# A change to a kernel

A Trainium2 kernel in raw Bass. Each change is traced through the code before it is run; then its result is given, and at the end why.

## The inputs

From the reference program:

~~~python
D_MODEL = 1024
BATCH = 1
SEQ = 512
DEPTH = 1
DEC_BATCH = 8
DEC_SEQ = 4
PAST_LEN = 2048
PAGE_SIZE = 128
HEAD_DIM = 64
ATTN_WIDTH = D_MODEL // 2
N_HEADS = ATTN_WIDTH // HEAD_DIM
CONV_WIDTH = D_MODEL - ATTN_WIDTH
CONV_K = 3
MIX_WIDTH = ATTN_WIDTH + CONV_WIDTH
IN_COLS = 3 * ATTN_WIDTH + 3 * CONV_WIDTH
BRANCHES = ((128, 1), (512, 4), (2048, 16))
W_MAX = 2048
Q_BLOCK = 128
ROPE_THETA = 10000.0
N_EXPERTS = 64
TOP_K = 8
N_GROUPS = 8
TOPK_GROUPS = 4
D_EXPERT = D_MODEL // 4
D_SHARED = D_EXPERT
ROUTED_SCALE = 2.5
MOE_BLOCK = 128
EPS = 1e-6
kernel_name = 'hymba_dilated_conv_moe_step'
_drawn_inputs = setup_inputs
def setup_inputs(seed: int = 0) -> dict:
    key = jax.random.key(seed)
    ks = jax.random.split(key, 24)
    def nrm(k, shape, scale):
        return jax.random.normal(k, shape, jnp.float32) * scale
    d = D_MODEL
    buf = min(W_MAX, PAST_LEN)
    return {
        'x_prompt': nrm(ks[0], (BATCH, SEQ, d), 1.0),
        'x_sample': nrm(ks[1], (DEC_BATCH, DEC_SEQ, d), 1.0),
        'c_prompt': nrm(ks[2], (BATCH, d), 1.0),
        'c_sample': nrm(ks[3], (DEC_BATCH, d), 1.0),
        'cache_k': nrm(ks[4], (DEPTH, DEC_BATCH, buf, N_HEADS, HEAD_DIM), 1.0),
        'cache_v': nrm(ks[5], (DEPTH, DEC_BATCH, buf, N_HEADS, HEAD_DIM), 1.0),
        'state_conv': nrm(ks[6], (DEPTH, DEC_BATCH, CONV_K - 1, CONV_WIDTH), 1.0),
        'w_ada': nrm(ks[7], (DEPTH, d, 6 * d), 0.5 * d ** -0.5),
        'b_ada': nrm(ks[8], (DEPTH, 6 * d), 0.02),
        'w_in': nrm(ks[9], (DEPTH, d, IN_COLS), d ** -0.5),
        'conv_w': nrm(ks[10], (DEPTH, CONV_K, CONV_WIDTH), CONV_K ** -0.5),
        'g_attn_out': 1.0 + nrm(ks[11], (DEPTH, ATTN_WIDTH), 0.02),
        'g_conv_out': 1.0 + nrm(ks[12], (DEPTH, CONV_WIDTH), 0.02),
        'w_out': nrm(ks[13], (DEPTH, MIX_WIDTH, d), MIX_WIDTH ** -0.5),
        'w_router': nrm(ks[14], (DEPTH, d, N_EXPERTS), d ** -0.5),
        'router_bias': nrm(ks[15], (DEPTH, N_EXPERTS), 0.01),
        'w_exp_gate': nrm(ks[16], (DEPTH, N_EXPERTS, d, D_EXPERT), d ** -0.5),
        'w_exp_up': nrm(ks[17], (DEPTH, N_EXPERTS, d, D_EXPERT), d ** -0.5),
        'w_exp_down': nrm(ks[18], (DEPTH, N_EXPERTS, D_EXPERT, d), D_EXPERT ** -0.5),
        'w_sh_gate': nrm(ks[19], (DEPTH, d, D_SHARED), d ** -0.5),
        'w_sh_up': nrm(ks[20], (DEPTH, d, D_SHARED), d ** -0.5),
        'w_sh_down': nrm(ks[21], (DEPTH, D_SHARED, d), D_SHARED ** -0.5),
        'g_final': 1.0 + nrm(ks[22], (d,), 0.02),
    }
def setup_inputs(seed=0):
    import zlib
    import numpy as np
    out = dict(_drawn_inputs(seed))
    spreads = {}
    factors = {'g_attn_out': 3.823, 'g_conv_out': 4.006, 'g_final': 2.812}
    for name, (base, spread) in spreads.items():
        noise = np.random.default_rng([zlib.crc32(name.encode()), seed]).standard_normal(out[name].shape)
        drawn = base * np.exp(spread * noise) if base else spread * noise
        out[name] = jnp.asarray(drawn.astype(out[name].dtype))
    for name, factor in factors.items():
        out[name] = (out[name] * factor).astype(out[name].dtype)
    return out
~~~

## The kernel

This version passes the check below. Parts that the changes do not touch are left out, as marked.

~~~python
import numpy as np
from contextlib import ExitStack
import concourse.bass as bass
from concourse import mybir
F32 = mybir.dt.float32
BF16 = mybir.dt.bfloat16
I32 = mybir.dt.int32
U32 = mybir.dt.uint32
ALU = mybir.AluOpType
ACT = mybir.ActivationFunctionType
AX = mybir.AxisListType
P = 128
D = 1024
KC = D // P
SEQ, DEC_B, DEC_T = 512, 8, 4
NS = DEC_B * DEC_T
NTOK = SEQ + NS
NPT = SEQ // P
NT = NPT + 1
HEADS, HD = 8, 64
W = HEADS * HD
WC = W // P
PAST, WIN = 2048, 512
WIN0 = PAST - WIN
SPARSE = WIN0 // 16
SK = WIN + 4 * SPARSE + NS
NE, TOPK, NGRP, GSZ = 64, 8, 8, 8
FE = 256
EPS = 1e-6
NADA, NIN = 12, 6
MAXB = (NTOK * TOPK + NE * (P - 1)) // P
TRIPS = -(-MAXB // 3)
OUTSIDE = 8192
BRANCHES = ((128, 1), (512, 4), (2048, 16))
C_ID, C_IOTA, C_BASE, C_TRI, C_ONE = 0, 128, 256, 384, 512
C_LOW, C_VALID, C_IP, C_TRIP, C_LP = 640, 704, 709, 710, 743
C_POW = C_LP + NT * 5
C_END = C_POW + 1
A_PM, A_PN = 0, 512
A_SM = 1024
A_SN = A_SM + 2 * SK
A_BD = A_SN + 2 * SK
A_SEL = A_BD + W
A_END = A_SEL + 2 * NS
def rows(t):
    return P if t < NPT else NS
def branch_count(dist):
    n = np.zeros(dist.shape, np.float32)
    for w, d in BRANCHES:
        n += (dist >= 0) & (dist <= w) & (dist % d == 0)
    return n
# ... lines 52 to 98 left out
def layer(nc, io):
    ctx = ExitStack()
    def sem(name):
        return ctx.enter_context(nc.semaphore(name))
    def keep(name, shape, dt=F32):
        return ctx.enter_context(nc.sbuf_tensor("sb_" + name, shape, dt))
    psum = ctx.enter_context(nc.psum_tensor("psum", [P, 8, 512], F32))
    mod_rows = nc.dram_tensor("mod_rows", (1 + DEC_B, 6 * D), F32, kind="Internal").ap()
    h_rows = nc.dram_tensor("h_rows", (NTOK, D), F32, kind="Internal").ap()
    expert_rows = nc.dram_tensor("expert_rows", (NTOK * TOPK, D), F32, kind="Internal").ap()
# ... lines 109 to 117 left out
    def store(eng, dst, src):
        n_stores[0] += 1
        return eng.dma_start(dst, src).then_inc(stored, 16)
    def bc_row(ap_row, n):
        return ap_row.broadcast_to([n, ap_row.shape[1]])
    def mod_sample(j):
        return mod_rows[1:1 + DEC_B, j * D:(j + 1) * D].unsqueeze(1).broadcast_to([DEC_B, DEC_T, D])
    def stage_1():
        st = ExitStack()
        def tmp(name, shape, dt=F32):
            return st.enter_context(nc.sbuf_tensor("sb_" + name, shape, dt))
# ... lines 129 to 167 left out
        with nc.Block() as block:
            @block.sync
            def _(sp):
                for n in range(NADA + NIN):
                    if n >= 4:
                        if n - 4 < NADA:
                            sp.wait_ge(w_used, n - 3)
                        else:
                            sp.wait_ge(proj, NT * (n - 3 - NADA))
                    src = (io["w_ada"][0][:, n * 512:(n + 1) * 512] if n < NADA else
                           io["w_in"][0][:, order[n - NADA] * W:(order[n - NADA] + 1) * W])
                    sp.dma_start(ring[:, n % 4], src.rearrange("(k p) n -> p k n", p=P)).then_inc(w_in[n % 4], 16)
                sp.wait_ge(qk_ok, 2 * NT)
                sp.wait_ge(v_ok, NT)
                for name, src in (("k", k_sb), ("v", v_sb)):
                    store(sp, io[name + "_prompt"].rearrange("a b (t p) h d -> p (a b t) (h d)", p=P), src[:, 0:NPT, :])
                    store(sp, io[name + "_sample"].rearrange("a b t h d -> (a b t) (h d)"), src[0:NS, NPT, :])
                sp.wait_ge(tail_sb, 1)
                store(sp, io["conv_prompt"].rearrange("a b t n -> (a b t) n"), tail_rows[0:2, :])
                store(sp, io["conv_sample"].rearrange("a b t n -> (a b t) n"), tail_rows[2:, :])
            @block.gpsimd
            def _(pool):
                pool.memset(v_sb[:, NPT, :], 0.0).then_inc(pads, 1)
                pool.memset(up[:, :, 0:2], 0.0).then_inc(pads, 1)
                pool.dma_start(rope[:, :, :, :], io["rope"].rearrange("p (a t n) -> p a t n", a=2, t=NT)).then_inc(small_in, 16)
                pool.dma_start(state[:, :], io["state_conv"].rearrange("a b t n -> (a b t) n")).then_inc(small_in, 16)
                for j in range(3):
                    pool.dma_start(convw[:, j, :], io["conv_w"][0, j].rearrange("(c p) -> p c", p=P),
                                   allow_slow_non_contiguous=True).then_inc(small_in, 16)
                for j, g in enumerate(("g_attn_out", "g_conv_out")):
                    pool.dma_start(gains[:, j, :], io[g][0].rearrange("(c p) -> p c", p=P),
                                   allow_slow_non_contiguous=True).then_inc(small_in, 16)
                for ready, dst, src in ((ms_ok, ss[:, 0], ss[:, 1]), (cms_ok, conv_r, cs)):
                    pool.wait_ge(ready, 1)
                    for r, a, b in ((P, 0, NPT), (NS, NPT, NT)):
                        pool.tensor_tensor(dst[0:r, a:b], src[0:r, a:b], cst[0:r, C_POW:C_POW + 1].broadcast_to([r, b - a]), ALU.pow).then_inc(rs_ok, 1)
                pool.wait_ge(rs_ok, 4)
            @block.scalar
            def _(act):
                act.dma_start(c_sb[0:1, 0, :], io["c_prompt"]).then_inc(c_in, 16)
                act.dma_start(c_sb[1:, 0, :], io["c_sample"]).then_inc(c_in, 16)
                act.dma_start(cst[:, :], io["cst"]).then_inc(cst_in, 16)
                act.dma_start(xh[:, 0:NPT, :], io["x_prompt"][0].rearrange("(t p) n -> p t n", p=P)).then_inc(x_in, 16)
                act.dma_start(xh[0:NS, NPT, :], io["x_sample"].rearrange("b t n -> (b t) n")).then_inc(x_in, 16)
                act.dma_start(mod, bc_row(io["b_ada"], 1 + DEC_B)).then_inc(bias_in, 16)
                act.wait_ge(c_in, 32)
                act.activation(c_sb[:, 1, :], c_sb[:, 0, :], ACT.Exp, scale=-1.0).then_inc(c_exp, 1)
                for n in range(NADA):
                    act.wait_ge(mod_ok, n + 1)
                    act.dma_start(mod_rows[:, n * 512:(n + 1) * 512], mod[:, n * 512:(n + 1) * 512]).then_inc(mod_out, 16)
                    if n == 3:
                        act.wait_ge(mod_out, 64)
                        for j, dst in ((0, bc_shift), (1, bc_scale)):
                            act.dma_start(dst[:, 0, :], bc_row(mod_rows[0:1, j * D:(j + 1) * D], P)).then_inc(bc_in, 16)
                            act.dma_start(dst[0:NS, 1, :], mod_sample(j)).then_inc(bc_in, 16)
                for t in range(NT):
                    act.wait_ge(hT_ps, 2 * t + 1)
                    act.copy(hT[:, 0:4, t * P:t * P + rows(t)],
                             psum[:, 3 + (2 * t) % 4, :].rearrange("p (k n) -> p k n", k=4)[:, :, 0:rows(t)]).then_inc(hT_a, 1)
                act.wait_ge(pads, 1)
                for t in range(NT):
                    act.wait_ge(proj, 2 * NT + t + 1)
                    act.copy(v_sb[0:rows(t), t, :], psum[0:rows(t), (2 * NT + t) % 3, :]).then_inc(v_ok, 1)
                for m in range(WC):
                    act.wait_ge(cmm, m + 1)
                    act.copy(hcT[:, m, 0:SEQ], psum[:, 3 + m % 2, :])
                    act.copy(hcT[:, m, SEQ:], psum[:, 5 + m % 2, 0:NS]).then_inc(hc_ok, 1)
                act.wait_ge(small_in, 7 * 16)
                for m in range(WC):
                    act.wait_ge(gcb_ok, WC + m + 1)
                    act.activation(hcT[:, m, :], convT[:, m, :], ACT.Square).then_inc(sq_ok, 1)
                    act.activation(convg[:, m, :], convT[:, m, :], ACT.Copy, scale=gains[:, 1, m:m + 1]).then_inc(sq_ok, 1)
                act.wait_ge(mod_out, NADA * 16)
            @block.vector
            def _(v):
                n_step = [0]
                def step(ins):
                    n_step[0] += 1
                    ins.then_inc(v_step, 1)
                def settle():
                    v.wait_ge(v_step, n_step[0])
# ... lines 249 to 265 left out
                settle()
                v.sem_inc(ms_ok, 1)
                v.wait_ge(bias_in, 16)
                for n in range(NADA):
# ... lines 270 to 292 left out
                for j, dst in ((0, q_sb), (1, k_sb)):
                    for t in range(NT):
# ... lines 295 to 309 left out
                        settle()
                        v.sem_inc(qk_ok, 1)
                v.wait_ge(pads, 2)
                v.wait_ge(st_ok, 1)
                for m in range(WC):
# ... lines 315 to 321 left out
                    settle()
                    v.sem_inc(gcb_ok, 1)
                    cp = convT[:, m, 0:SEQ]
                    cq = convT[:, m, SEQ:].rearrange("p (b t) -> p b t", b=DEC_B)
                    for j in range(3):
                        wj = convw[:, j, m:m + 1]
                        if j == 0:
                            step(v.tensor_scalar(cp, up[:, m, 0:SEQ], wj, None, ALU.mult))
                            step(v.tensor_scalar(cq, uss[:, :, 0:DEC_T], wj, None, ALU.mult))
                        else:
                            settle()
                            step(v.scalar_tensor_tensor(cp, up[:, m, j:j + SEQ], wj, cp, ALU.mult, ALU.add))
# ... lines 334 to 336 left out
                settle()
                v.sem_inc(tail_ok, 1)
                for m in range(WC):
                    v.wait_ge(cmm, 2 * WC + m + 1)
# ... lines 341 to 343 left out
                    settle()
                    v.sem_inc(gcb_ok, 1)
                v.wait_ge(tail_ps, 1)
                v.tensor_copy(tail_rows[:, :], psum[0:18, 0, :]).then_inc(tail_sb, 1)
# ... lines 348 to 350 left out
                settle()
                v.sem_inc(cms_ok, 1)
            @block.tensor
            def _(pe):
# ... lines 355 to 385 left out
                for j in range(3):
                    n = NADA + j
                    pe.wait_ge(w_in[n % 4], 16 * (n // 4 + 1))
                    for t in range(NT):
# ... lines 390 to 393 left out
                        if i >= 3:
                            if i - 3 < 2 * NT:
                                pe.wait_ge(qk_ok, i - 2)
                            else:
                                pe.wait_ge(v_ok, i - 2 - 2 * NT)
                        for k in range(KC):
# ... lines 400 to 402 left out
                for j in range(3):
                    n = NADA + 3 + j
                    pe.wait_ge(w_in[n % 4], 16 * (n // 4 + 1))
                    for m in range(WC):
                        i = j * WC + m
                        if i >= 2:
                            if i - 2 < WC:
                                pe.wait_ge(hc_ok, i - 1)
                            else:
                                pe.wait_ge(gcb_ok, i - 1 - WC)
                        for k in range(KC):
# ... lines 414 to 431 left out
    def load_expert(eng, dst, gate, up_, down, signal):
        gu = dst[:, 0:KC * 2 * FE].rearrange("p (k n) -> p k n", k=KC)
        eng.dma_start(gu[:, :, 0:FE], gate.rearrange("(k p) n -> p k n", p=P)).then_inc(signal, 16)
        eng.dma_start(gu[:, :, FE:], up_.rearrange("(k p) n -> p k n", p=P)).then_inc(signal, 16)
        eng.dma_start(dst[:, KC * 2 * FE:].rearrange("p (k n) -> p k n", k=2),
                      down.rearrange("(k p) n -> p k n", p=P)).then_inc(signal, 16)
    def stage_2():
        st = ExitStack()
        def tmp(name, shape, dt=F32):
            return st.enter_context(nc.sbuf_tensor("sb_" + name, shape, dt))
# ... lines 442 to 475 left out
        def load_cache(eng, dst, cache, b, signal):
            c = cache[0, b].rearrange("r h d -> r (h d)")
            eng.dma_start(dst[:, 0:4, :], c[WIN0:, :].rearrange("(p t) n -> p t n", t=4)).then_inc(signal, 16)
            eng.dma_start(dst[0:SPARSE, 4:8, :],
                          c[0:WIN0, :].rearrange("(j s) n -> j s n", s=16)[:, 0:4, :]).then_inc(signal, 16)
        with nc.Block() as block:
            @block.sync
            def _(sp):
                sp.dma_start(masks[:, :], io["masks"]).then_inc(masks_in, 16)
                def key(b):
                    if b >= 2:
                        sp.wait_ge(ssc, 4 * (b - 1))
                    load_cache(sp, kring[:, b % 2], io["cache_k"], b, k_in[b % 2])
                def value(b):
                    if b >= 4:
                        sp.wait_ge(spv, b - 3)
                    load_cache(sp, vring[:, b % 4], io["cache_v"], b, v_in[b % 4])
                for b in range(4):
                    if b == 1:
                        sp.wait_ge(stored, 6 * 16)
                    key(b)
                    value(b)
                for b in (4, 6):
                    key(b)
                    key(b + 1)
                    value(b)
                    value(b + 1)
                sp.wait_ge(ssc, 4 * DEC_B)
                sp.dma_start(wout, io["w_out"][0].rearrange("(k p) n -> p k n", p=P)).then_inc(wout_in, 16)
                sp.wait_ge(spv, 6)
                load_expert(sp, shared, io["w_sh_gate"][0], io["w_sh_up"][0], io["w_sh_down"][0], shared_in)
            @block.gpsimd
            def _(pool):
                pool.memset(qz[:, :, :, :], 0.0).then_inc(zeroed, 1)
                pool.memset(spT[:, 8, :], 0.0).then_inc(zeroed, 1)
            @block.scalar
            def _(act):
                for i in range(2 * WC):
                    act.wait_ge(turn_ps, i + 1)
                    act.copy((qT, kT)[i % 2][:, i // 2, :], psum[:, 4 + i % 2, :]).then_inc(turn_ok, 1)
                N = NPT * HEADS
                for n in range(N + 2):
                    if n < N:
                        act.wait_ge(sc_read, n + 1)
                        w = (n // HEADS + 1) * P
                        act.activation(probs[:, n % 3, 0:w], probs[:, n % 3, 0:w], ACT.Exp,
                                       bias=nmax[:, n:n + 1], scale=-1.0).then_inc(exp_ok, 1)
                    m = n - 2
                    if m >= 0:
                        act.wait_ge(pT_ps, m + 1)
                        if m >= 2:
                            act.wait_ge(pv, m - 1)
                        w = (m // HEADS + 1) * P
                        act.copy(pT[:, m % 2, 0:w], psum[:, 4 + m % 2, 0:w]).then_inc(pT_ok, 1)
                for g in range(2):
                    for e in range(16 * g, 16 * g + 16):
                        act.wait_ge(kt_ps, e + 1)
                        if e >= 2:
                            act.wait_ge(ssc, e - 1)
                        act.copy(KTs[:, e % 2, 0:WIN], psum[:, e % 2, :]).then_inc(kt_a, 1)
                    act.wait_ge(ssc_read, g + 1)
                    act.activation(sp_[:, :], sp_[:, :], ACT.Exp, bias=snm[:, g, 2:3], scale=-1.0).then_inc(sexp, 1)
                    act.wait_ge(spt_ps, g + 1)
                    act.copy(spT[:, 0:4, :], psum[:, 0, :].rearrange("p (t n) -> p t n", t=4)).then_inc(spt_a, 1)
            @block.vector
            def _(v):
                n_step = [0]
                def step(ins):
                    n_step[0] += 1
                    ins.then_inc(v_step, 1)
                def settle():
                    v.wait_ge(v_step, n_step[0])
# ... lines 548 to 554 left out
                settle()
                v.sem_inc(new_ok, 1)
                v.wait_ge(masks_in, 16)
                N = NPT * HEADS
                def finish_tile(i):
                    v.wait_ge(pv, HEADS * (i + 1))
                    step(v.reciprocal(rden[:, i * HEADS:(i + 1) * HEADS], den[:, i * HEADS:(i + 1) * HEADS]))
                    settle()
                    v.tensor_tensor(attn[:, i, :].rearrange("p (h d) -> p h d", h=HEADS),
                                    psum[:, 6 + i % 2, :].rearrange("p (h d) -> p h d", h=HEADS),
                                    rden[:, i * HEADS:(i + 1) * HEADS].unsqueeze(2).broadcast_to([P, HEADS, HD]),
                                    ALU.mult).then_inc(pv_read, 1)
# ... lines 567 to 618 left out
            def _(pe):
# ... lines 620 to 632 left out
                N = NPT * HEADS
# ... lines 634 to 675 left out
                for g in range(2):
# ... lines 677 to 703 left out
                    for b in range(4 * g, 4 * g + 4):
                        lo = 32 * (b % 4)
                        pe.wait_ge(v_in[b % 4], 32 * (b // 4 + 1))
                        for t in range(9):
                            k = P if t < 4 or t == 8 else SPARSE
                            rhs = vring[0:k, b % 4, t, :] if t < 8 else v_sb[:, NPT, :]
                            last = pe.matmul(psum[lo:lo + 32, 6 + g, :], spT[0:k, t, lo:lo + 32], rhs,
                                             start=(t == 0), stop=(t == 8))
# ... lines 712 to 718 left out
    def stage_3():
        st = ExitStack()
        def tmp(name, shape, dt=F32):
            return st.enter_context(nc.sbuf_tensor("sb_" + name, shape, dt))
# ... lines 723 to 753 left out
        erun = [cf[:, 960 + 96 * n:960 + 96 * (n + 1)] for n in range(2)]
        nblk, cnt, first = (cf[:, 1152 + 64 * n:1152 + 64 * (n + 1)] for n in range(3))
        grp = cf[:, 1344:1384].rearrange("p (t g) -> p t g", t=NT)
        gok = cf[:, 1384:1424].rearrange("p (t g) -> p t g", t=NT)
        gneg = cf[:, 1424:1464].rearrange("p (t g) -> p t g", t=NT)
        top = cf[:, 1464:1504].rearrange("p (t g) -> p t g", t=NT)
        gsum, grec = cf[:, 1504:1509], cf[:, 1509:1514]
        blkf, tripf = cf[:, 1514:1515], cf[:, 1515:1516]
        maskb = cf[:, 1520:1520 + 160].bitcast(BF16).rearrange("p (t e) -> p t e", t=NT)
        trib = cf[:, 1680:1680 + 64].bitcast(BF16)
        oneb = cf[:, 1744:1744 + 64].bitcast(BF16)
        DN0 = 2 * NT
        names = ("x_in bc_in small_in ams rs an_ok aT_ps aT_ok prod_c prod_a tc_ok x2_ok ms h2_ok h2_ps h2_a h2_v logit "
                 "ex_ok zeroed mask_ok cnt_ps blk_ok tab_ps tab_ok table_ok consts_ok "
                 "sgu ssil shid sht shT  "
                 "list_mm list_ok oh_ok idx_ok xt_ps xt_a xt_v gu sil_ok hid_ok ht_ps ht_ok dn out_a out_v pick_ok go").split()
        s = {n: sem("s3_" + n) for n in names}
        h_out = [sem(f"s3_h_out{i}") for i in range(2)]
        w_in = [sem(f"s3_w{i}") for i in range(3)]
        gath = [sem(f"s3_gath{i}") for i in range(3)]
        scat = [sem(f"s3_scat{i}") for i in range(3)]
        v_step = sem("s3_v_step")
        def trips(eng):
            eng.wait_ge(s["tab_ok"], 1)
            return eng.value_load(tab[0:1, P:P + 1], min_val=0, max_val=TRIPS)
        def expert_of(eng, b):
            return eng.value_load(tab[0:1, bass.ds(b, 1)], min_val=0, max_val=NE - 1)
        def who(v, b, u):
            e = expert_of(v, b)
            v.tensor_tensor(blk[:, u, :].unsqueeze(2), gpos[:, :, bass.ds(e, 1)],
                            cst[:, bass.ds(b + C_BASE, 1)].unsqueeze(1).broadcast_to([P, NT, 1]), ALU.subtract).then_inc(s["blk_ok"], 1)
            v.tensor_copy(pick[:, u, :, :].unsqueeze(2), table[:, :, bass.ds(e, 1), :]).then_inc(s["pick_ok"], 1)
            v.wait_ge(s["blk_ok"], b + 1)
            for t in range(NT):
                last = v.tensor_scalar(oh[:, u, t, :], cst[:, C_IOTA:C_IOTA + P], blk[:, u, t:t + 1], None, ALU.is_equal)
            last.then_inc(s["oh_ok"], 1)
        def fill_list(pe, b, u):
            pe.wait_ge(s["oh_ok"], b + 1)
            pe.wait_ge(s["pick_ok"], b + 1)
            pe.wait_ge(s["list_ok"], b)
            for t in range(NT):
                last = pe.matmul(psum[:, 6, 0:9], oh[:, u, t, :], pick[:, u, t, :], start=(t == 0), stop=(t == NT - 1))
            last.then_inc(s["list_mm"], 1)
        def read_list(v, b, u):
            v.wait_ge(s["list_mm"], b + 1)
            v.tensor_reduce(got[:, u, :], psum[:, 6, 0:9].rearrange("p (a c) -> p a c", a=3), AX.X, ALU.add).then_inc(s["list_ok"], 1)
            v.wait_ge(s["list_ok"], b + 1)
            v.tensor_scalar(idx[:, u, 0:1], got[:, u, 0:1], float(OUTSIDE), None, ALU.add).then_inc(s["idx_ok"], 1)
            v.tensor_scalar(idx[:, u, 1:2], got[:, u, 1:2], float(TOPK * OUTSIDE), None, ALU.add).then_inc(s["idx_ok"], 1)
        def gather(pool, b, u, last_row):
            pool.wait_ge(s["idx_ok"], 2 * b + 2)
            pool.sem_inc(s["go"], 1)
            pool.indirect_dma_start(xg[:, u, :], None, h_rows, bass.IndirectOffsetOnAxis(ap=idx[:, u, 0:1], axis=0),
                                    bounds_check=last_row, oob_is_err=False).then_inc(gath[u], 16)
        def turn_rows(pe, b, u, arrived):
            pe.wait_ge(gath[u], arrived)
            for k in range(KC):
                last = pe.transpose(psum[:, 1 + k // 4, (k % 4) * P:(k % 4 + 1) * P], xg[:, u, k * P:(k + 1) * P], ident)
                if k % 4 == 3:
                    last.then_inc(s["xt_ps"], 1)
        def take_rows_a(act, b, u):
            act.wait_ge(s["xt_ps"], 2 * b + 1)
            act.copy(xT[:, u, 0:4, :], psum[:, 1, :].rearrange("p (k n) -> p k n", k=4)).then_inc(s["xt_a"], 1)
        def take_rows_v(v, b, u):
            v.wait_ge(s["xt_ps"], 2 * b + 2)
            v.tensor_copy(xT[:, u, 4:8, :], psum[:, 2, :].rearrange("p (k n) -> p k n", k=4)).then_inc(s["xt_v"], 1)
        def gate_up(pe, bank, r, lhs, w, done):
            gu = w[:, 0:KC * 2 * FE].rearrange("p (k n) -> p k n", k=KC)
            for k in range(KC):
                last = pe.matmul(psum[0:r, bank, :], lhs(k), gu[:, k, :], start=(k == 0), stop=(k == KC - 1))
            last.then_inc(done, 1)
        def down(pe, r, w, done, waits):
            dn = w[:, KC * 2 * FE:].rearrange("p (k n) -> p k n", k=2)
            for n in range(2):
                waits(n)
                for k in range(2):
                    last = pe.matmul(psum[0:r, 4 + n, :], hidT[:, k, 0:r], dn[:, k, n * 512:(n + 1) * 512],
                                     start=(k == 0), stop=(k == 1))
                last.then_inc(done, 1)
        def turn_hidden(pe, r, done):
            for k in range(2):
                last = pe.transpose(psum[:, 3, k * P:k * P + r], hid[0:r, k * P:(k + 1) * P], ident[0:r, 0:r])
            last.then_inc(done, 1)
        with nc.Block() as block:
            @block.sync
            def _(sp):
                sp.dma_start(x2[:, 0:NPT, :], io["x_prompt"][0].rearrange("(t p) n -> p t n", p=P)).then_inc(s["x_in"], 16)
                sp.dma_start(x2[0:NS, NPT, :], io["x_sample"].rearrange("b t n -> (b t) n")).then_inc(s["x_in"], 16)
                for n, j in enumerate((2, 3, 4)):
                    sp.dma_start(bc[:, n, 0, :], bc_row(mod_rows[0:1, j * D:(j + 1) * D], P)).then_inc(s["bc_in"], 16)
                    sp.dma_start(bc[0:NS, n, 1, :], mod_sample(j)).then_inc(s["bc_in"], 16)
                sp.dma_start(wr[:, :, :], io["w_router"][0].rearrange("(k p) n -> p k n", p=P)).then_inc(s["small_in"], 16)
                sp.dma_start(bias[:, :], bc_row(io["router_bias"], P)).then_inc(s["small_in"], 16)
                for t in range(NT):
                    sp.wait_ge(s["h2_ok"], t + 1)
                    sp.dma_start(h_rows[t * P:t * P + rows(t), :], work[0:rows(t), 1 + t % 2, :]).then_inc(h_out[t % 2], 16)
                nb = trips(sp)
                with sp.Fori(0, TRIPS) as i:
                    with sp.If(nb > i):
                        for u in range(3):
                            b = 3 * i + u
                            e = expert_of(sp, b)
                            sp.wait_ge(s["dn"], 2 * (b - 2) + DN0)
                            load_expert(sp, wslot[(u + 1) % 3],
                                        io["w_exp_gate"][0, bass.ds(e, 1)].rearrange("a d f -> (a d) f"),
                                        io["w_exp_up"][0, bass.ds(e, 1)].rearrange("a d f -> (a d) f"),
                                        io["w_exp_down"][0, bass.ds(e, 1)].rearrange("a d f -> (a d) f"), w_in[u])
            @block.gpsimd
            def _(pool):
                pool.memset(table[:, :, :, :].rearrange("p t e c -> p (t e c)"), 0.0).then_inc(s["zeroed"], 1)
                pool.wait_ge(s["zeroed"], 1)
                for t in range(NT):
                    pool.tensor_copy(table[:, t, :, 0:5],
                                     cst[:, C_LP + 5 * t:C_LP + 5 * t + 5].unsqueeze(1).broadcast_to([P, NE, 5])).then_inc(s["consts_ok"], 1)
                minus_half = cst[:, C_POW:C_POW + 1]
                def inverse_root(dst, src):
                    n = dst.shape[1]
                    pool.tensor_tensor(dst, src, minus_half[0:dst.shape[0]].broadcast_to([dst.shape[0], n]), ALU.pow).then_inc(s["rs"], 1)
                pool.wait_ge(s["ams"], 1)
                inverse_root(ss[:, 1, 0:NPT], ss[:, 0, 0:NPT])
                inverse_root(ss[0:NS, 1, NPT:], ss[0:NS, 0, NPT:])
                for t in range(NT):
                    pool.wait_ge(s["ms"], t + 1)
                    inverse_root(ss[0:rows(t), 3, t:t + 1], ss[0:rows(t), 2, t:t + 1])
                pool.wait_ge(s["h2_ps"], 2 * NT)
                pool.wait_ge(s["prod_a"], NT)
                pool.memset(cf[:, 0:1152], 0.0).then_inc(s["zeroed"], 1)
                pool.memset(scores, 1.0).then_inc(s["zeroed"], 1)
                for n in range(2):
                    pool.wait_ge(h_out[n], 16 * (3 - n))
                pool.memset(xg[:, :, :], 0.0).then_inc(s["zeroed"], 1)
                last_row, last_expert_row = pool.to_reg(NTOK - 1), pool.to_reg(NTOK * TOPK - 1)
                pool.wait_ge(s["zeroed"], 4)
                gather(pool, 0, 0, last_row)
                gather(pool, 1, 1, last_row)
                nb = trips(pool)
                with pool.Fori(0, TRIPS) as i:
                    with pool.If(nb > i):
                        for u in range(3):
                            b = 3 * i + u
                            pool.wait_ge(s["xt_ps"], 2 * b)
                            gather(pool, b + 2, (u + 2) % 3, last_row)
                            pool.wait_ge(s["out_a"], b + 1 + NT)
                            pool.wait_ge(s["out_v"], b + 1 + NT)
                            pool.sem_inc(s["go"], 1)
                            pool.indirect_dma_start(expert_rows, bass.IndirectOffsetOnAxis(ap=idx[:, u, 1:2], axis=0),
                                                    out[:, u, :], None, bounds_check=last_expert_row,
                                                    oob_is_err=False).then_inc(scat[u], 16)
                each, ahead = pool.snap(16 * nb), pool.snap(16 * nb + 16)
                for u in range(3):
                    pool.wait_ge(scat[u], each)
                for u in range(2):
                    pool.wait_ge(gath[u], ahead)
                pool.wait_ge(gath[2], each)
                pool.wait_ge(s["go"], 6 * nb + 2)
            @block.scalar
            def _(act):
                act.wait_ge(s["rs"], 2)
                for t in range(NT):
                    r = rows(t)
                    act.activation(attn[0:r, t, :], attn[0:r, t, :], ACT.Copy, scale=ss[0:r, 1, t:t + 1]).then_inc(s["an_ok"], 1)
                def take_attn(t):
                    act.wait_ge(s["aT_ps"], t + 1)
                    for c in range(WC):
                        last = act.activation(aT[:, t % 2, c, 0:rows(t)], psum[:, 0, c * P:c * P + rows(t)], ACT.Copy,
                                              scale=gains[:, 0, c:c + 1])
                    last.then_inc(s["aT_ok"], 1)
                def take_norm(t):
                    act.wait_ge(s["h2_ps"], 2 * t + 1)
                    act.copy(h2T[:, 0:4, t * P:t * P + rows(t)],
                             psum[:, 6, :].rearrange("p (k n) -> p k n", k=4)[:, :, 0:rows(t)]).then_inc(s["h2_a"], 1)
                for t in range(NT):
                    r = rows(t)
                    take_attn(t)
                    act.wait_ge(s["prod_c"], t + 1)
                    if t:
                        act.wait_ge(s["x2_ok"], t)
                    act.activation(work[0:r, 0, :], psum[0:r, 4:6, :].rearrange("p a n -> p (a n)"), ACT.Copy,
                                   scale=conv_r[0:r, t:t + 1]).then_inc(s["tc_ok"], 1)
                    if t:
                        take_norm(t - 1)
                take_norm(NT - 1)
                act.wait_ge(s["logit"], NT)
                act.wait_ge(s["zeroed"], 3)
                act.activation(scores[:, 0:NPT, :], psum[:, 1, 0:NPT * NE].rearrange("p (t e) -> p t e", t=NPT), ACT.Exp, scale=-1.0)
                act.activation(scores[0:NS, NPT, :], psum[0:NS, 1, NPT * NE:NT * NE], ACT.Exp, scale=-1.0).then_inc(s["ex_ok"], 1)
                def shared(t):
                    r = rows(t)
                    act.wait_ge(s["sgu"], t + 1)
                    if t:
                        act.wait_ge(s["shid"], t)
                    act.activation(sil[0:r], psum[0:r, 7 * (t % 2), 0:FE], ACT.Silu).then_inc(s["ssil"], 1)
                    act.wait_ge(s["sht"], t + 1)
                    if t:
                        act.wait_ge(s["dn"], 2 * t)
                    act.copy(hidT[:, :, 0:r], psum[:, 3, 0:2 * P].rearrange("p (k n) -> p k n", k=2)[:, :, 0:r]).then_inc(s["shT"], 1)
                    act.wait_ge(s["dn"], 2 * t + 1)
                    act.copy(ysh[0:r, t, 0:512], psum[0:r, 4, :]).then_inc(s["out_a"], 1)
                for t in range(NT):
                    shared(t)
                take_rows_a(act, 0, 0)
                nb = trips(act)
                with act.Fori(0, TRIPS) as i:
                    with act.If(nb > i):
                        for u in range(3):
                            b = 3 * i + u
                            act.wait_ge(s["gu"], b + 1)
                            act.activation(sil, psum[:, 0, 0:FE], ACT.Silu).then_inc(s["sil_ok"], 1)
                            take_rows_a(act, b + 1, (u + 1) % 3)
                            act.wait_ge(s["ht_ps"], b + 1)
                            act.copy(hidT, psum[:, 3, 0:2 * P].rearrange("p (k n) -> p k n", k=2)).then_inc(s["ht_ok"], 1)
                            act.wait_ge(s["dn"], 2 * b + 1 + DN0)
                            act.wait_ge(scat[u], 16 * i)
                            act.activation(out[:, u, 0:512], psum[:, 4, :], ACT.Copy, scale=got[:, u, 2:3]).then_inc(s["out_a"], 1)
            @block.vector
            def _(v):
                n_step = [0]
                def step(ins):
                    n_step[0] += 1
                    ins.then_inc(v_step, 1)
                    v.wait_ge(v_step, n_step[0])
                for t in range(NT):
                    r = rows(t)
                    step(v.tensor_tensor_reduce(work[0:r, 1, 0:W], attn[0:r, t, :], attn[0:r, t, :], 1.0, 0.0,
                                                ALU.mult, ALU.add, ss[0:r, 2, t:t + 1]))
                step(v.tensor_scalar(ss[:, 0, 0:NPT], ss[:, 2, 0:NPT], 1.0 / W, EPS, ALU.mult, ALU.add))
                step(v.tensor_scalar(ss[0:NS, 0, NPT:], ss[0:NS, 2, NPT:], 1.0 / W, EPS, ALU.mult, ALU.add))
                v.sem_inc(s["ams"], 1)
                v.wait_ge(s["rs"], 2)
                v.wait_ge(s["bc_in"], 6 * 16)
# ... lines 984 to 986 left out
                def residual(t):
# ... lines 988 to 994 left out
                    step(v.tensor_tensor(h, psum[0:r, 2:4, :].rearrange("p a n -> p (a n)"), work[0:r, 0, :], ALU.add))
                    v.sem_inc(s["x2_ok"], 1)
                    step(v.tensor_tensor(h, h, bc[0:r, 0, a, :], ALU.mult))
                    step(v.tensor_tensor(x2[0:r, t, :], x2[0:r, t, :], h, ALU.add))
                    step(v.tensor_tensor_reduce(h, x2[0:r, t, :], x2[0:r, t, :], 1.0, 0.0, ALU.mult, ALU.add, ss[0:r, 0, t:t + 1]))
                    step(v.tensor_scalar(ss[0:r, 2, t:t + 1], ss[0:r, 0, t:t + 1], 1.0 / D, EPS, ALU.mult, ALU.add))
                    v.sem_inc(s["ms"], 1)
                    v.wait_ge(s["rs"], 3 + t)
                    step(v.scalar_tensor_tensor(h, x2[0:r, t, :], ss[0:r, 3, t:t + 1], bc[0:r, 2, a, :], ALU.mult, ALU.mult))
                    step(v.tensor_tensor(h, h, bc[0:r, 1, a, :], ALU.add))
                    v.sem_inc(s["h2_ok"], 1)
                def take_norm(t):
                    v.wait_ge(s["h2_ps"], 2 * t + 2)
                    v.tensor_copy(h2T[:, 4:8, t * P:t * P + rows(t)],
                                  psum[:, 7, :].rearrange("p (k n) -> p k n", k=4)[:, :, 0:rows(t)]).then_inc(s["h2_v"], 1)
# ... lines 1010 to 1039 left out
                def choose():
# ... lines 1041 to 1066 left out
                    step(v.tensor_copy(oneb, cst[:, C_ONE:C_ONE + P]))
                    v.sem_inc(s["mask_ok"], 1)
                def running(a, b, width, first):
                    step(v.tensor_copy(a[..., 32:], first))
                    for n in (1, 2, 4, 8, 16, 32):
                        step(v.tensor_tensor(b[..., 32:], a[..., 32:], a[..., 32 - n:width - n], ALU.add))
                        a, b = b, a
                    return a
                def fill_table():
                    total = running(run[0], run[1], 96, mask)
                    v.wait_ge(s["consts_ok"], NT)
                    step(v.tensor_tensor(table[:, :, :, 5], total[..., 32:], mask, ALU.subtract))
                    step(v.tensor_copy(table[:, :, :, 6], gate))
                    step(v.tensor_tensor(ra, gate, table[:, :, :, 6], ALU.subtract))
                    step(v.tensor_copy(table[:, :, :, 7], ra))
                    step(v.tensor_tensor(rb, ra, table[:, :, :, 7], ALU.subtract))
                    step(v.tensor_copy(table[:, :, :, 8], rb))
                    v.sem_inc(s["table_ok"], 1)
                def queues():
                    v.wait_ge(s["cnt_ps"], 1)
# ... lines 1087 to 1102 left out
                    step(v.tensor_copy(tab[0:1, P:P + 1], tripf[0:1, :]))
                    v.sem_inc(s["table_ok"], 1)
                    v.wait_ge(s["tab_ps"], 1)
                    step(v.tensor_copy(tab[0:1, 0:P], psum[0:1, 2, 384:512]))
                    v.sem_inc(s["tab_ok"], 1)
                parts = [groups, choose, fill_table, queues]
                parts[0]()
                for t in range(NT):
# ... lines 1111 to 1114 left out
                    v.tensor_tensor(hid[0:r], psum[0:r, 7 * (t % 2), FE:], sil[0:r], ALU.mult).then_inc(s["shid"], 1)
                    v.wait_ge(s["dn"], 2 * t + 2)
                    v.tensor_copy(ysh[0:r, t, 512:], psum[0:r, 5, :]).then_inc(s["out_v"], 1)
                    if t + 1 < len(parts):
                        parts[t + 1]()
                    if t == 3:
                        who(v, 0, 0)
                        who(v, 1, 1)
                        read_list(v, 0, 0)
                        read_list(v, 1, 1)
                take_rows_v(v, 0, 0)
                nb = trips(v)
                with v.Fori(0, TRIPS) as i:
                    with v.If(nb > i):
                        for u in range(3):
                            b = 3 * i + u
                            w = (u + 2) % 3
                            v.wait_ge(s["list_mm"], b)
                            who(v, b + 2, w)
                            v.wait_ge(s["sil_ok"], b + 1)
                            v.tensor_tensor(hid, psum[:, 0, FE:], sil, ALU.mult).then_inc(s["hid_ok"], 1)
                            if u == 0:
                                v.wait_ge(scat[w], 16 * i)
                            else:
                                v.wait_ge(scat[w], 16 * i + 16)
                            read_list(v, b + 2, w)
                            take_rows_v(v, b + 1, (u + 1) % 3)
                            v.wait_ge(s["dn"], 2 * b + 2 + DN0)
                            v.wait_ge(scat[u], 16 * i)
                            v.tensor_scalar(out[:, u, 512:], psum[:, 5, :], got[:, u, 2:3], None, ALU.mult).then_inc(s["out_v"], 1)
            @block.tensor
            def _(pe):
                pe.wait_ge(wout_in, 16)
                for t in range(NT + 1):
                    if t < NT:
                        r = rows(t)
                        pe.wait_ge(s["an_ok"], t + 1)
                        if t:
                            pe.wait_ge(s["aT_ok"], t)
                        for c in range(WC):
                            last = pe.transpose(psum[:, 0, c * P:c * P + r], attn[0:r, t, c * P:(c + 1) * P], ident[0:r, 0:r])
                        last.then_inc(s["aT_ps"], 1)
                        if t:
                            pe.wait_ge(s["tc_ok"], t)
# ... lines 1159 to 1194 left out
                for t in range(NT):
# ... lines 1196 to 1209 left out
                    if t == 2:
                        pe.wait_ge(s["mask_ok"], 1)
                        for a in range(NT):
                            for c in range(a + 1):
                                pe.matmul(psum[:, 2, a * NE:(a + 1) * NE], trib if c == a else oneb, maskb[:, c, :],
                                          start=(c == 0), stop=(c == a))
                        for c in range(NT):
# ... lines 1217 to 1219 left out
                    def free(n):
                        if t:
                            pe.wait_ge(s[("out_a", "out_v")[n]], t)
                    down(pe, r, wslot[0], s["dn"], free)
                pe.wait_ge(s["tab_ok"], 1)
                turn_rows(pe, 0, 0, 16)
                nb = trips(pe)
                with pe.Fori(0, TRIPS) as i:
                    with pe.If(nb > i):
                        for u in range(3):
                            b = 3 * i + u
                            n1 = (u + 1) % 3
                            w = wslot[n1]
                            pe.wait_ge(w_in[u], 48 * i + 48)
                            pe.wait_ge(s["xt_a"], b + 1)
                            pe.wait_ge(s["xt_v"], b + 1)
                            gate_up(pe, 0, P, lambda k: xT[:, u, k, :], w, s["gu"])
                            fill_list(pe, b + 2, (u + 2) % 3)
                            turn_rows(pe, b + 1, n1, 16 * i + (16 if u < 2 else 32))
                            pe.wait_ge(s["hid_ok"], b + 1)
                            turn_hidden(pe, P, s["ht_ps"])
                            pe.wait_ge(s["ht_ok"], b + 1)
                            down(pe, P, w, s["dn"], lambda n: pe.wait_ge(s[("out_a", "out_v")[n]], b + NT))
        stage_4(x2, ysh, h2T[:, :, :].rearrange("p k n -> p (k n)"), work)
        st.close()
    def stage_4(x2, ysh, room, work):
# ... lines 1246 to 1249 left out
        H = TOPK // 2
# ... lines 1251 to 1256 left out
        with nc.Block() as block:
            @block.sync
            def _(sp):
                sp.dma_start(gate2[:, 0, :], bc_row(mod_rows[0:1, 5 * D:], P)).then_inc(bc_in, 16)
                sp.dma_start(gate2[0:NS, 1, :], mod_sample(5)).then_inc(bc_in, 16)
                sp.dma_start(gfin, bc_row(io["g_final"].unsqueeze(0), P)).then_inc(bc_in, 16)
                for t in range(NT):
                    r = rows(t)
                    if t >= 3:
                        sp.wait_ge(y_ok, t - 2)
                    for a, signal in ((0, first_in), (H, second_in)):
                        sp.dma_start(ring[0:r, t % 3, a:a + H, :],
                                     rows_of[t * P:t * P + r, a:a + H, :]).then_inc(signal[t % 3], 16)
                sp.wait_ge(stored, 16 * n_stores[0])
            @block.gpsimd
            def _(pool):
                for t in range(NT):
                    r = rows(t)
                    pool.wait_ge(ms, t + 1)
                    pool.tensor_tensor(ss[0:r, 2, t:t + 1], ss[0:r, 1, t:t + 1], cst[0:r, C_POW:C_POW + 1], ALU.pow).then_inc(rs, 1)
            @block.scalar
            def _(act):
                for t in range(NT):
                    act.wait_ge(y_ok, t + 1)
                    dst = (io["y_prompt"][0, t * P:(t + 1) * P, :] if t < NPT else
                           io["y_sample"].rearrange("b t n -> (b t) n"))
                    act.dma_start(dst, work[0:rows(t), t % 2, :]).then_inc(y_out[t % 2], 16)
                act.wait_ge(y_out[0], 3 * 16)
                act.wait_ge(y_out[1], 2 * 16)
            @block.tensor
            def _(pe):
                for t in range(NT):
                    r = rows(t)
                    pe.wait_ge(first_in[t % 3], 16 * (t // 3 + 1))
                    if t >= 2:
                        pe.wait_ge(sum_read, t - 1)
                    for n in range(2):
                        cols = slice(n * 512, (n + 1) * 512)
                        pe.matmul(psum[0:r, 2 * (t % 2) + n, :], ident[0:r, 0:r], ysh[0:r, t, cols], start=True, stop=False)
                        for k in range(H):
                            last = pe.matmul(psum[0:r, 2 * (t % 2) + n, :], ident[0:r, 0:r], ring[0:r, t % 3, k, cols],
                                             start=False, stop=(k == H - 1))
                    last.then_inc(sums, 1)
            @block.vector
            def _(v):
                n_step = [0]
                def step(ins):
                    n_step[0] += 1
                    ins.then_inc(v_step, 1)
                    v.wait_ge(v_step, n_step[0])
                for t in range(NT):
                    r, b = rows(t), 2 * (t % 2)
                    y = work[0:r, t % 2, :]
                    v.wait_ge(second_in[t % 3], 16 * (t // 3 + 1))
                    if t >= 2:
                        v.wait_ge(y_out[t % 2], 16 * (t // 2))
                    step(v.tensor_tensor(y, ring[0:r, t % 3, H, :], ring[0:r, t % 3, H + 1, :], ALU.add))
                    for k in range(H + 2, TOPK):
                        step(v.tensor_tensor(y, y, ring[0:r, t % 3, k, :], ALU.add))
                    v.wait_ge(sums, t + 1)
                    step(v.tensor_tensor(y, psum[0:r, b:b + 2, :].rearrange("p a n -> p (a n)"), y, ALU.add))
                    v.sem_inc(sum_read, 1)
                    if t == 0:
                        v.wait_ge(bc_in, 48)
                    step(v.tensor_tensor(y, y, gate2[0:r, t // NPT, :], ALU.mult))
                    step(v.tensor_tensor(x2[0:r, t, :], x2[0:r, t, :], y, ALU.add))
                    step(v.tensor_tensor_reduce(y, x2[0:r, t, :], x2[0:r, t, :], 1.0, 0.0, ALU.mult, ALU.add, ss[0:r, 0, t:t + 1]))
                    step(v.tensor_scalar(ss[0:r, 1, t:t + 1], ss[0:r, 0, t:t + 1], 1.0 / D, EPS, ALU.mult, ALU.add))
                    v.sem_inc(ms, 1)
                    v.wait_ge(rs, t + 1)
                    v.scalar_tensor_tensor(y, x2[0:r, t, :], ss[0:r, 2, t:t + 1], gfin[0:r], ALU.mult, ALU.mult).then_inc(y_ok, 1)
    kv = ExitStack()
    keeps = {n: kv.enter_context(nc.sbuf_tensor("sb_" + n, [P, NT, W], F32)) for n in "kv"}
# ... lines 1330 to 1334 left out
_INS = ['x_prompt', 'x_sample', 'c_prompt', 'c_sample', 'cache_k', 'cache_v', 'state_conv', 'w_ada', 'b_ada',
        'w_in', 'conv_w', 'g_attn_out', 'g_conv_out', 'w_out', 'w_router', 'router_bias', 'w_exp_gate',
        'w_exp_up', 'w_exp_down', 'w_sh_gate', 'w_sh_up', 'w_sh_down', 'g_final']
_OUTS = {'y_prompt': (1, SEQ, D), 'y_sample': (DEC_B, DEC_T, D),
# ... lines 1339 to 1341 left out
def build(nc, shapes):
    io = {n: nc.dram_tensor(n, s, F32, kind="ExternalInput").ap() for n, s in shapes.items()}
    io |= {n: nc.dram_tensor(n, s, F32, kind="ExternalOutput").ap() for n, s in _OUTS.items()}
    layer(nc, io)
def kernel(**inputs):
    import concourse.bacc as bacc
    from concourse.bass_utils import run_bass_kernel_spmd
    arrays = {n: np.ascontiguousarray(inputs[n]) for n in _INS}
    for n, a in zip(("cst", "masks", "rope"), constants()):
        arrays[n] = a
    nc = bacc.Bacc("TRN2", target_bir_lowering=False, num_devices=1)
    build(nc, {n: a.shape for n, a in arrays.items()})
    r = run_bass_kernel_spmd(nc, [arrays], core_ids=[0])
    return tuple(r.results[0][n] for n in _OUTS)
~~~

## The check

Each version is built for the chip and then run in the instruction-level simulator with its race detector on. The run must end, and the outputs must be finite and agree with the reference within bounds. A version can fail by a data race, a semaphore race, a deadlock, NaN or inf, wrong values, a read of memory that it has not written, or a refusal by the build. The simulator fills memory that was never written with NaN and refuses most reads of bytes that still belong to an earlier tile.

## Change 1, to the kernel above

~~~diff
--- before.py
+++ after.py
@@ -766,7 +766,7 @@
         names = ("x_in bc_in small_in ams rs an_ok aT_ps aT_ok prod_c prod_a tc_ok x2_ok ms h2_ok h2_ps h2_a h2_v logit "
                  "ex_ok zeroed mask_ok cnt_ps blk_ok tab_ps tab_ok table_ok consts_ok "
                  "sgu ssil shid sht shT  "
-                 "list_mm list_ok oh_ok idx_ok xt_ps xt_a xt_v gu sil_ok hid_ok ht_ps ht_ok dn out_a out_v pick_ok go").split()
+                 "list_mm list_ok oh_ok idx_ok xt_ps xt_a xt_v gu sil_ok hid_ok ht_ps ht_ok dn out_a out_v pick_ok go slot_free").split()
         s = {n: sem("s3_" + n) for n in names}
         h_out = [sem(f"s3_h_out{i}") for i in range(2)]
         w_in = [sem(f"s3_w{i}") for i in range(3)]
@@ -790,7 +790,8 @@
         def fill_list(pe, b, u):
             pe.wait_ge(s["oh_ok"], b + 1)
             pe.wait_ge(s["pick_ok"], b + 1)
-            pe.wait_ge(s["list_ok"], b)
+            if not isinstance(b, int) or b:
+                pe.wait_ge(s["list_ok"], b)
             for t in range(NT):
                 last = pe.matmul(psum[:, 6, 0:9], oh[:, u, t, :], pick[:, u, t, :], start=(t == 0), stop=(t == NT - 1))
             last.then_inc(s["list_mm"], 1)
@@ -882,6 +883,7 @@
                 for n in range(2):
                     pool.wait_ge(h_out[n], 16 * (3 - n))
                 pool.memset(xg[:, :, :], 0.0).then_inc(s["zeroed"], 1)
+                pool.sem_inc(s["slot_free"], 3)
                 last_row, last_expert_row = pool.to_reg(NTOK - 1), pool.to_reg(NTOK * TOPK - 1)
                 pool.wait_ge(s["zeroed"], 4)
                 gather(pool, 0, 0, last_row)
@@ -891,7 +893,7 @@
                     with pool.If(nb > i):
                         for u in range(3):
                             b = 3 * i + u
-                            pool.wait_ge(s["xt_ps"], 2 * b)
+                            pool.wait_ge(s["xt_ps"], 2 * b + 2)
                             gather(pool, b + 2, (u + 2) % 3, last_row)
                             pool.wait_ge(s["out_a"], b + 1 + NT)
                             pool.wait_ge(s["out_v"], b + 1 + NT)
@@ -899,13 +901,16 @@
                             pool.indirect_dma_start(expert_rows, bass.IndirectOffsetOnAxis(ap=idx[:, u, 1:2], axis=0),
                                                     out[:, u, :], None, bounds_check=last_expert_row,
                                                     oob_is_err=False).then_inc(scat[u], 16)
+                            pool.wait_ge(scat[u], 16 * i + 16)
+                            pool.sem_inc(s["slot_free"], 1)
                 each, ahead = pool.snap(16 * nb), pool.snap(16 * nb + 16)
                 for u in range(3):
-                    pool.wait_ge(scat[u], each)
+                    pool.wait_ge(scat[u], ahead)
                 for u in range(2):
                     pool.wait_ge(gath[u], ahead)
                 pool.wait_ge(gath[2], each)
                 pool.wait_ge(s["go"], 6 * nb + 2)
+                pool.wait_ge(s["slot_free"], 3 * nb + 3)
             @block.scalar
             def _(act):
                 act.wait_ge(s["rs"], 2)
@@ -963,7 +968,7 @@
                             act.wait_ge(s["ht_ps"], b + 1)
                             act.copy(hidT, psum[:, 3, 0:2 * P].rearrange("p (k n) -> p k n", k=2)).then_inc(s["ht_ok"], 1)
                             act.wait_ge(s["dn"], 2 * b + 1 + DN0)
-                            act.wait_ge(scat[u], 16 * i)
+                            act.wait_ge(s["slot_free"], b + 1)
                             act.activation(out[:, u, 0:512], psum[:, 4, :], ACT.Copy, scale=got[:, u, 2:3]).then_inc(s["out_a"], 1)
             @block.vector
             def _(v):
@@ -1129,18 +1134,14 @@
                         for u in range(3):
                             b = 3 * i + u
                             w = (u + 2) % 3
-                            v.wait_ge(s["list_mm"], b)
+                            v.wait_ge(s["list_mm"], b + 1)
                             who(v, b + 2, w)
                             v.wait_ge(s["sil_ok"], b + 1)
                             v.tensor_tensor(hid, psum[:, 0, FE:], sil, ALU.mult).then_inc(s["hid_ok"], 1)
-                            if u == 0:
-                                v.wait_ge(scat[w], 16 * i)
-                            else:
-                                v.wait_ge(scat[w], 16 * i + 16)
+                            v.wait_ge(s["slot_free"], b + 3)
                             read_list(v, b + 2, w)
                             take_rows_v(v, b + 1, (u + 1) % 3)
                             v.wait_ge(s["dn"], 2 * b + 2 + DN0)
-                            v.wait_ge(scat[u], 16 * i)
                             v.tensor_scalar(out[:, u, 512:], psum[:, 5, :], got[:, u, 2:3], None, ALU.mult).then_inc(s["out_v"], 1)
             @block.tensor
             def _(pe):
~~~

### Trace

1. Hunks in order.
   - `names` gains `slot_free`: one more semaphore.
   - `fill_list` skips its `list_ok` wait when `b` is the Python integer 0 (PSUM bank 6).
   - Pool prologue: adds `pool.sem_inc(s["slot_free"], 3)`.
   - Pool loop: the `xt_ps` wait before the gather goes from `2 * b` to `2 * b + 2` (slots of `xg`).
   - Pool loop: adds a wait on `scat[u]` for `16 * i + 16` and an increment of `slot_free`.
   - Pool tail: the `scat[u]` wait goes from `each` to `ahead`, and a `slot_free` wait for `3 * nb + 3` is added.
   - ScalarE: the wait before `out[:, u, 0:512]` moves from `scat[u]` to `slot_free >= b + 1`.
   - VectorE: `list_mm` goes from `b` to `b + 1`. The `scat[w]` pair becomes `slot_free >= b + 3`. The `scat[u]` wait before `out[:, u, 512:]` is removed.

2. New semaphore. The stage 3 string holds roughly fifty names and stages 1 and 2 a few dozen each as far as printed, and the Trainium skill's overview gives 256 hardware semaphores per NeuronCore, of which some are reserved. One more is small growth. MAXB is (4352 + 8128) // 128 = 97 and TRIPS is 33, so `slot_free` stays near 102 at most. Every increment of it is on the Pool queue, so no two engines can satisfy one wait in differing order.

3. `fill_list`: can the skipped wait matter? `wait_ge(list_ok, 0)` is met at once. In the loop `b + 2` comes from the loop register and is not an `int`, so the wait stays; the first loop call asks `list_ok >= 2`, which is lists 0 and 1 read out of bank 6. Closed by `if not isinstance(b, int) or b:`.

4. Values of `slot_free`. It starts at 3. In trip b, Pool issues scatter b, waits `scat[u] >= 16 * i + 16`, then adds 1, so after trip b it is b + 4. At i = 0, u = 0 the wait asks 16 and scatter 0 supplies 16. At i = 5, u = 2 (b = 17), slot 2 has had 6 scatters, 96, and the wait asks 96. The Trainium skill's DMA page says the full 16 means the data landed. Only one scatter is in flight per `scat[u]`, so a partial count cannot be made up by a later one.

5. ScalarE's write of `out[:, u, 0:512]`: is the slot free? For b = 0, 1, 2 the wait asks 1, 2, 3, met by the initial 3, and no scatter has read those slots. For b = 3 it asks 4, which comes after scatter 0 completes; slot 0 was last read by scatter 0. For b = 17 it asks 18, scatter 14 complete, the same slot 2. Closed by `act.wait_ge(s["slot_free"], b + 1)`.

6. VectorE's write of `out[:, u, 512:]` lost its own wait. Earlier in the same trip VectorE passes `slot_free >= b + 3`, i.e. scatter b - 1 complete. Pool finishes scatters one at a time, so scatter b - 3 is complete too. That covers the removed wait.

7. `read_list(v, b + 2, w)` rewrites `got[:, w]` and `idx[:, w]`, last belonging to block b - 1. Readers of that slot are ScalarE's scale (`out_a`), VectorE's own scale (`out_v`) and, before it on VectorE, the two `tensor_scalar` calls of `read_list` for block b - 1, gather b - 1 and scatter b - 1. Scatter b - 1 was issued after `out_a` and `out_v` of b - 1, and its data came through `turn_rows(b - 1)` on the gathered rows. `slot_free >= b + 3` therefore orders all of them. At b = 0 the value 3 passes and slot 2 is unused.

8. Could `list_mm >= b + 1` block VectorE? At b = 0 it asks 1; the prologue `read_list` calls already waited for 1 and 2. At b = 7, `read_list(9 - 1)` in trip 6 had waited for `list_mm >= 9`, and the new wait asks 8. Already met, and stronger than the needed b for reuse of `oh[:, w]` and `pick[:, w]`.

9. Could `xt_ps >= 2 * b + 2` deadlock in the loop? It asks for `turn_rows(b)`. For b = 0 that is the TensorE prologue, fed by prologue gather 0. For b = 1 it is TensorE trip 0, which needs gather 1, also prologue. For b = 2 it is TensorE trip 1, which needs gather 2, issued in Pool trip 0. Gather 2 needs `idx_ok >= 6`, from VectorE trip 0 after `slot_free >= 3`. In general gather b + 2 needs VectorE trip b, which needs scatter b - 1, which needs `out_a` and `out_v` of trip b - 1, both behind TensorE's `down` of trip b - 1. That chain only goes backwards in b. The Pool wait on scatter b holds back only gather b + 3; TensorE trip b + 1 needs gather b + 2, issued before that wait. No cycle.

10. Pool tail: is each total reachable? `nb` outer trips run, since the body is under `pool.If(nb > i)`. Each trip issues one scatter per u.
    - `scat[u]` therefore ends at 16 * nb. Its only printed increment is `.then_inc(scat[u], 16)` in the loop; there is no prologue scatter.
    - `gath[0]` and `gath[1]` have one prologue gather each plus one per trip: 16 * nb + 16 = `ahead`. `gath[2]` ends at 16 * nb = `each`. `go` gets 2 + 6 * nb. `slot_free` gets 3 + 3 * nb. All these match their waits.
    - `pool.wait_ge(scat[u], ahead)` asks 16 * nb + 16. With nb = 20 the semaphore stops at 320 and the wait asks 336.

11. Might some other increment supply the missing 16? The stage's omitted lines from the definition of `scat` onward lie in VectorE and TensorE code. The unchanged counts rule out an initial 16: the deleted VectorE wait for `16 * i + 16` before reusing a slot meant exactly i + 1 scatters, and step 4's new wait depends on the same count. The old `each` also equals the loop total. So Pool stops at the first tail wait, on u = 0, for any nb, even 0.

12. What follows from that stop. Pool never leaves stage 3's block, so the stage cannot close and stage 4 is not reached. The other engines finish their loops first and no engine has a scatter left to issue.

13. Weighing. Steps 4 to 9 find the new slot accounting ordered, with no race met earlier in the loop. The fault in step 10 does not depend on schedule: three waits ask for one scatter more than is ever issued. The forecast is a hang at the end of the expert loop, on `scat[0]`.

Verdict before the run: it deadlocks (chance of passing: 3 in 100).

### Result

The version deadlocked.

~~~text
DeadlockException: Deadlock detected!
simulate(): machine quiescent with 5 timeline(s) still parked — deadlock:
  The program has branches, so an instruction said to be still to come may never run.
  Core 0: PL is stuck at I-2948 (EventSemaphore): s3_scat0 (Sem234) is 400 and must be >= 416. Everything found on this core that adds to it has run; PL I-2888 (DMACopy, kernel.py:901) is the last in program order.
  Core 0: SP is stuck at I-4292 (EventSemaphore, just before kernel.py:1261): barrier_Pool_Activation_PE_DVE_SP_release (Sem97) is 0 and must be >= 1. PL I-4295 (EventSemaphore, just before kernel.py:1277) would add 4, but comes 8 instructions after I-2948, where PL is stuck; 1 more instruction would add to it.
  Core 0: ACT is stuck at I-4286 (EventSemaphore, just before kernel.py:1284): barrier_Pool_Activation_PE_DVE_SP_release (Sem97) is 0 and must be >= 1. PL I-4295 (EventSemaphore, just before kernel.py:1277) would add 4, but comes 8 instructions after I-2948, where PL is stuck; 1 more instruction would add to it.
  Core 0: DVE is stuck at I-4290 (EventSemaphore, just before kernel.py:1314): barrier_Pool_Activation_PE_DVE_SP_release (Sem97) is 0 and must be >= 1. PL I-4295 (EventSemaphore, just before kernel.py:1277) would add 4, but comes 8 instructions after I-2948, where PL is stuck; 1 more instruction would add to it.
  ... the rest is left out
~~~

## Trying a fix

Step 10 found it. PL is parked at I-2948, where `s3_scat0` is 400 and must be >= 416: `16 * nb` against `ahead`, with nb = 25. The SP, ACT and DVE lines shown only wait behind PL. The three `scat` waits must ask for `each` again.

~~~diff
--- before.py
+++ after.py
@@ -906,5 +906,5 @@
                 each, ahead = pool.snap(16 * nb), pool.snap(16 * nb + 16)
                 for u in range(3):
-                    pool.wait_ge(scat[u], ahead)
+                    pool.wait_ge(scat[u], each)
                 for u in range(2):
                     pool.wait_ge(gath[u], ahead)
~~~

Each `scat[u]` ends at `16 * nb`, which is `each`, so the three tail waits are met; the `gath`, `go` and `slot_free` totals already match. The risk is a fault in stage 4, which had not run, or a race that the hang hid. All scatters complete before Pool's loop ends, and `slot_free` rises only on Pool, one scatter at a time. A second fault looks unlikely. Chance of passing: 94 in 100.

The patched version passed the check.

The run confirms that `each` is reachable and that nothing behind the stop, stage 4 included, fails the check; the patched version was not run on a chip. The patch cures the fault and gives up one line of the change, no overlap. "must ask for `each` again" is too strong: `pool.wait_ge(scat[u], 16 * i + 16)` in the loop already covers every scatter, so the tail waits on `scat` are redundant.

## Why change 1 failed

The rule that decides is that a wait for more than all its increments supply can never be met. It comes from the code and the message; the Trainium skill's page on hangs lists an unsatisfiable semaphore wait as a usual cause, so a chip would hang too (not run). Before the change the tail asked for the loop's own total, and `ahead` served only the two `gath` slots with a prologue gather.

The trace in hindsight. Step 10 decided it, for every slot. Its example used 20 for `nb`; the run had 25. Step 11's doubt about a hidden increment is settled by the message, which found nothing further to add. Step 12's claim that the other engines finish their loops fits SP, ACT and DVE parked at the barrier. Step 9's "only" is too narrow: the Pool wait on scatter b also holds back scatter b + 1 and the `slot_free` increment that VectorE's trip b + 1 waits for; its conclusion that there is no cycle stands. Step 3 leaned on the prologue `fill_list` calls, which stand in left-out lines; step 8 rests on the prologue `read_list` calls, which are printed. The patched version keeps the new slot accounting of steps 4 to 9 and passed with the race detector on.

To carry over. When a change alters the count that a wait asks of a semaphore, or the increments of that semaphore, add up the increments that can land without that wait being met first; the count must not exceed the sum. Here the extra one earned by a prologue gather did not extend to scatters issued only in the loop.
